# A change to a kernel

A Trainium2 kernel in raw Bass. Each change is traced through the code before it is run; then its result is given, and at the end why.

## The inputs

From the reference program:

~~~python
D_MODEL = 1024
BATCH = 1
SEQ = 512
DEPTH = 2
N_A_LAYERS = DEPTH // 2
N_B_LAYERS = DEPTH - N_A_LAYERS
SSM_GROUP = 16
SSM_GROUPS = D_MODEL // SSM_GROUP
SSM_STATE = 64
SSM_CHUNK = 128
DT_MIN = 1e-3
DT_MAX = 1e-1
HEAD_DIM = 64
N_HEADS = D_MODEL // HEAD_DIM
N_KV_HEADS = N_HEADS // 4
GQA_GROUP = N_HEADS // N_KV_HEADS
WINDOW = 128
ATTN_BLOCK = 128
ROPE_THETA = 500000.0
ROT_DIM = HEAD_DIM // 4
D_FF = 4 * D_MODEL
PLE_DIM = 256
RMS_EPS = 1e-6
NEG_INF = -1e30
RET_HEADS = 8
RET_DK = 64
RET_DV = 128
RET_CHUNK = 128
CONV_W = 1024
CONV_K = 3
MLA_HEADS = 8
MLA_NOPE = 128
MLA_ROPE = 64
MLA_DV = 128
Q_LORA = 384
KV_LORA = 256
ROPE_BASE = 10000.0
EPS = 1e-6
N_EVEN = (DEPTH + 1) // 2
N_ODD = DEPTH // 2
RET_QK = RET_HEADS * RET_DK
RET_V = RET_HEADS * RET_DV
EVEN_SPLITS = (RET_QK, RET_QK, RET_V, RET_V, CONV_W, CONV_W, CONV_W, CONV_W)
EVEN_IN = sum(EVEN_SPLITS)
EVEN_MIX = RET_V + CONV_W
MLA_QK = MLA_NOPE + MLA_ROPE
MLA_V = MLA_HEADS * MLA_DV
def setup_inputs(seed=0):
    out = dict(first_inputs(seed))
    for name, value in second_inputs(seed + 1).items():
        if name != "x":
            out[name + "_2"] = value
    return out
def setup_inputs(seed=0):
    import zlib
    import numpy as np
    out = dict(_drawn_inputs(seed))
    spreads = {}
    factors = {'norm_mix': 3.442,
     'ssm_lambda_re': 8.0,
     'kv_norm': 5.161,
     'attn_sinks': 3.323,
     'norm_ple': 8.0,
     'post_norm_2': 2.852,
     'even_conv_b_2': 8.0,
     'ret_gn_2': 5.016,
     'q_a_norm_2': 8.0,
     'kv_a_norm_2': 4.708}
    for name, (base, spread) in spreads.items():
        noise = np.random.default_rng([zlib.crc32(name.encode()), seed]).standard_normal(out[name].shape)
        drawn = base * np.exp(spread * noise) if base else spread * noise
        out[name] = __import__('jax').numpy.asarray(drawn.astype(out[name].dtype))
    for name, factor in factors.items():
        out[name] = (out[name] * factor).astype(out[name].dtype)
    return out
~~~

## The kernel

This version passes the check below. Parts that the changes do not touch are left out, as marked.

~~~python
from contextlib import ExitStack
import numpy as np
import concourse.bass as bass
from concourse import mybir
F32 = mybir.dt.float32
FR = mybir.dt.float32r
I32 = mybir.dt.int32
ALU = mybir.AluOpType
ACT = mybir.ActivationFunctionType
AX_X = mybir.AxisListType.X
P = 128
TOK = 512
D = 1024
KT = D // P
FF = 4 * D
CHUNKS = FF // D
PLE = 256
EPS = 1e-6
NEG = -1e30
GR, GH, NST = 64, 16, 64
ST = P // GH
NC = TOK // ST
SG = 8
NSL = GR // SG
W8 = SG * P
HD, NKV, GQA, WIN = 64, 4, 4, 128
NB = TOK // P
RH, RDK = 8, 64
MH, MN, MR = 8, 128, 64
QL, KL = 384, 256
RING = 4
LEAD = RING - 1
PHASES = [
    ("proj0", 2, 4), ("glu", 16, 1),
    *[(f"{k}0_{c}", 8, 1) for k, c in (("up", 0), ("up", 1), ("down", 0), ("up", 2), ("down", 1), ("up", 3), ("down", 2), ("down", 3))],
# ... lines 36 to 39 left out
N_OUT = {"eout": 8}
# ... lines 41 to 45 left out
NS = _s
assert NS % RING == 0
XT = {}
# ... lines 49 to 54 left out
CC = {}
# ... lines 56 to 60 left out
NCC = _c
GC = {}
# ... lines 63 to 67 left out
NGC = _c
TWO_PI = 2 * np.pi
ROUND = 12582912.0
PI_A = 6.28125
PI_B = float(np.float32(np.round((TWO_PI - PI_A) * 2**20) / 2**20))
PI_C = float(TWO_PI - PI_A - PI_B)
PI_IN = 3.1415925
class Chain:
    def __init__(self, eng, sem):
        self.eng, self.sem, self.n, self.at = eng, sem, 0, None
    def now(self):
        return self.n if self.at is None else self.n + self.at[0] * self.at[1]
    def link(self, ins):
        ins.then_inc(self.sem, 1)
        self.n += 1
        self.eng.wait_ge(self.sem, self.now())
    def each(self, i, per):
        self.at, self.first = (i, per), self.n
    def done(self, count):
        assert self.n - self.first == self.at[1], (self.n - self.first, self.at[1])
        self.n, self.at = self.first + self.at[1] * count, None
def program(nc, a):
    with ExitStack() as top:
        def sem(name):
            return top.enter_context(nc.semaphore(name))
        def area(stack, name, shape, dt=F32):
            return stack.enter_context(nc.sbuf_tensor(name, shape, dt))
        ps = top.enter_context(nc.psum_tensor("ps", [P, 8, 512], F32))
        NRM, SX, SY, SZ = 4, 5, 6, 7
# ... lines 97 to 99 left out
        with ExitStack() as s5:
# ... lines 101 to 114 left out
            E = area(s5, "E", [P, SG, P])
            ET = area(s5, "ET", [P, SG, P])
            G = area(s5, "G", [P, 2, SG * P])
            Wc = area(s5, "Wc", [P, GR, NC])
            Wsn = area(s5, "Wsn", [P, GR, NC])
            T = area(s5, "T", [P, ST * GH, GR])
            S = area(s5, "S", [P, GR, NC])
# ... lines 122 to 138 left out
        cols = area(main, "cols", [P, 64])
        X = {}
        def pair(stack, name, tiles=KT):
            X[name] = (area(stack, name + "h", [P, tiles, TOK], FR), area(stack, name + "l", [P, tiles, TOK], FR))
        pair(main, "A")
        with ExitStack() as st:
# ... lines 145 to 150 left out
            with ExitStack() as st2:
# ... lines 152 to 154 left out
                v1 = area(st2, "v1", [P, NB, 256])
                rope1 = area(st2, "rope1", [P, 2, TOK])
                msk1 = area(st2, "msk1", [P, 3, 256])
                sm1 = area(st2, "sm1", [P, 2, 2, 256])
                pt1 = area(st2, "pt1", [P, 2, 512])
            with ExitStack() as st2:
                q2 = area(st2, "q2", [P, 4, TOK])
                k2 = area(st2, "k2", [P, 4, TOK])
                v2 = area(st2, "v2", [P, NB, D])
                sgr = area(st2, "sgr", [P, KT, TOK])
            with ExitStack() as st2:
                ybuf = area(st2, "ybuf", [P, KT, TOK])
        with ExitStack() as st2:
            for k in ("C",):
                area(st2, "pad_c", [P, 2 * KT * TOK])
            area(st2, "pad_b", [P, 3 * KT * TOK])
            rmask = area(st2, "rmask", [P, RH, P])
            xi = area(st2, "xi", [P, 4, P])
            cu = area(st2, "cu", [P, TOK + 2])
            cy = area(st2, "cy", [P, TOK])
        with ExitStack() as st:
            qn = area(st, "qn", [P, MH, TOK])
            kn = area(st, "kn", [P, MH, TOK])
            qr = area(st, "qr", [P, 4, TOK])
            kr = area(st, "kr", [P, TOK])
            v3 = area(st, "v3", [P, NB, D])
            sg3 = area(st, "sg3", [P, KT, TOK])
            cm = area(st, "cm", [P, TOK])
            sm3 = area(st, "sm3", [P, 2, TOK])
        with ExitStack() as st:
            ybuf3 = area(st, "ybuf3", [P, KT, TOK])
        ysc = nc.dram_tensor("ysc", [NSL, P, 512], F32, kind="Internal").ap()
# ... lines 187 to 200 left out
        rope_done = sem("rope_done")
# ... lines 202 to 214 left out
        sc_ps, sc_out, p_ready, pt_ps, pt_ready, o_ps, o_out = (sem(n) for n in ("sc_ps", "sc_out", "p_ready", "pt_ps", "pt_ready", "o_ps", "o_out"))
        rk_ps, rs_ps, rk_sb, rs_sb, rkv_ps, rpv, r_ps, r_out = (
            sem(n) for n in ("rk_ps", "rs_ps", "rk_sb", "rs_sb", "rkv_ps", "rpv", "r_ps", "r_out"))
        def C(name):
            return cst[:, CC[name]]
        def gain(name, m):
            return gp[:, GC[name].start + m:GC[name].start + m + 1]
        eps = C("eps")
        U1 = 8 * 2 * 2
        U3 = MH * NB
        MSCALE = float(MN + MR) ** -0.5
        LAT_K = {"qb": 3, "kvb": 2}
# ... lines 227 to 266 left out
        def _(pool):
            nc.gpsimd.memset(T[:, :, :], 0.0).then_inc(t_zero, 1)
            with pool.Fori(0, NS // RING) as i:
                for r in range(RING):
                    pool.wait_ge(hi_ready, RING * i + r + 1)
                    nc.gpsimd.tensor_tensor(wlo[:, r, :], raw[:, r, :], whi[:, r, :].bitcast(F32), ALU.subtract).then_inc(lo_ready, 1)
        @block.scalar
        def _(act):
# ... lines 275 to 278 left out
            act.wait_ge(in_lam, 16)
            nc.scalar.activation(tab[:, 0, :], lam[:, 2, :], ACT.Exp).then_inc(tabs, 1)
            act.wait_ge(in_x, 16)
            nc.scalar.activation(S[:, :, :], u[:, :, :], ACT.Square).then_inc(sq_x, 1)
# ... lines 283 to 286 left out
            ch.link(nc.scalar.activation(tab[:, 7, :], tab[:, 4, :], ACT.Abs))
            nc.scalar.activation(tab[:, 8, :], tab[:, 7, :], ACT.Sin, bias=C("halfpi"), scale=-1.0).then_inc(tabs, 1)
            act.wait_ge(ss_ps, 1)
            nc.scalar.activation(ssum[:, 1, :], ps[:, NRM, 0:NC], ACT.Sqrt, bias=eps, scale=1.0 / D).then_inc(std_x, 1)
# ... lines 291 to 307 left out
            def split_strip(t, seg, slot=None, turn=None):
                if slot is None:
                    slot, turn = t % RING, t // RING + 1
                act.wait_ge(raw_in[slot], 16 * turn)
                if not isinstance(seg, int) or seg > 0:
                    act.wait_ge(seg_done, seg)
                nc.scalar.activation(whi[:, slot, :], raw[:, slot, :], ACT.Copy).then_inc(hi_ready, 1)
            def ahead(name, l):
                t = S0[name] + l + LEAD
                if t < NS:
                    split_strip(t, SEG0[name] + SEGS[name] * l)
            def ahead_loop(name, i, j):
                t = S0[name] + j + LEAD
                split_strip(None, SEG0[name] + SEGS[name] * j + SEGS[name] * RING * i, t % RING, t // RING + 1 + i)
            def answer(ins):
                ins.then_inc(to_dve, 1)
            def asked():
                got[0] += 1
                act.wait_ge(to_act, got[0])
            def high(dst, m, src, scale=None):
                if scale is None:
                    nc.scalar.activation(X[dst][0][:, m, :], src, ACT.Copy).then_inc(x_hi, 1)
                else:
                    nc.scalar.activation(X[dst][0][:, m, :], src, ACT.Copy, scale=scale).then_inc(x_hi, 1)
                xs[0] += 1
            def root(n):
                nrm[0] += 1
                act.wait_ge(nrm_ps, nrm[0])
                nc.scalar.activation(std[:, :], ps[:, NRM, :], ACT.Sqrt, bias=eps, scale=1.0 / n).then_inc(nrm_std, 1)
            for t in range(LEAD):
                split_strip(t, 0)
# ... lines 339 to 409 left out
            for j in range(2):
                act.wait_ge(vt_ps, j + 1)
                nc.scalar.copy(v1[:, :, j * P:(j + 1) * P], ps[:, NRM, :].rearrange("p (n d) -> p n d", n=NB)).then_inc(vt_done, 1)
            def exp1(un):
                b, q0 = un // 2 % 2, 16 * (un % 2)
                sink = gain("sink", un // 4 * 2 + b)
                asked()
                for n in range(2):
                    nc.scalar.activation(sm1[:, un % 2, n, :], sm1[:, un % 2, n, :], ACT.Exp, bias=cols[:, q0 + 4 + n:q0 + 5 + n],
                                         scale=float(HD) ** -0.5, accum_out=cols[:, q0 + 6 + n:q0 + 7 + n])
                answer(nc.scalar.activation(cols[:, q0 + 8:q0 + 10], cols[:, q0 + 4:q0 + 6], ACT.Exp, bias=sink))
            exp1(0)
            for un in range(U1):
                if un + 1 < U1:
                    exp1(un + 1)
                act.wait_ge(pt_ps, un + 1)
                nc.scalar.copy(pt1[:, un % 2, :], ps[:, 2 + un % 2, :]).then_inc(pt_ready, 1)
                if un % 4 == 1 and un > 4:
                    m = un // 4 - 1
# ... lines 429 to 455 left out
            def value(n, dst, m):
                act.wait_ge(vt_ps, n + 1)
                nc.scalar.copy(dst[:, :, m * P:(m + 1) * P], ps[:, SZ, :].rearrange("p (n d) -> p n d", n=NB)).then_inc(vt_done, 1)
            for m in range(8):
                ahead("even", 8 + m)
# ... lines 461 to 482 left out
            def post(name):
                for m in range(KT):
                    for l in ((2 * m, 2 * m + 1) if name == "eout" else (m,)):
                        ahead(name, l)
                    act.wait_ge(evac, OUT0[name] + m + 1)
                    answer(nc.scalar.activation(sq[:, :], (ybuf if name == "eout" else ybuf3)[:, m, :], ACT.Square))
                root(D)
            post("eout")
            act.dma_start(cm[:, :], a["cm"]).then_inc(in_cm, 16)
            for m in range(KT):
                asked()
# ... lines 494 to 517 left out
                    for m in range(4 * (l - 2), 4 * (l - 1)):
                        value(10 + m, v3, m)
            def exp3(un):
                n, q0 = (un % NB + 1) * P, 8 * (un % 2)
                asked()
                answer(nc.scalar.activation(sm3[:, un % 2, 0:n], sm3[:, un % 2, 0:n], ACT.Exp, bias=cols[:, q0 + 1:q0 + 2],
                                            scale=MSCALE, accum_out=cols[:, q0 + 2:q0 + 3]))
            exp3(0)
            for un in range(U3):
                n = (un % NB + 1) * P
                if un + 1 < U3:
                    exp3(un + 1)
                act.wait_ge(pt_ps, U1 + un + 1)
                nc.scalar.copy(ev[:, un % 2, 0:n], ps[:, 2 + un % 2, 0:n]).then_inc(pt_ready, 1)
                if un % NB == 1 and un > NB:
                    act.wait_ge(o_out, un // NB)
                    high("A", un // NB - 1, sg[:, :])
            act.wait_ge(o_out, MH)
# ... lines 536 to 539 left out
        def _(pe):
# ... lines 541 to 543 left out
            pe.wait_ge(ss_x, 1)
            nc.tensor.matmul(ps[:, NRM, 0:NC], blk[:, :], ssum[:, 0, :], start=True, stop=True).then_inc(ss_ps, 1)
            def second_turn(sl):
                pe.wait_ge(z_ready, sl + 1)
                if sl:
                    pe.wait_ge(s_ready, sl)
                nc.tensor.matmul(ps[:, SZ, :], C("permz"), z2[:, :], start=True, stop=True).then_inc(zp, 1)
            for sl in range(NSL):
                pe.wait_ge(e_ready, sl + 1)
# ... lines 553 to 560 left out
                        last = nc.tensor.transpose(ps[:, 2 + half, g * P:(g + 1) * P], E[:, 4 * half + g, :], C("ident"))
# ... lines 562 to 571 left out
                pe.wait_ge(v_sb, sl + 1)
                nc.tensor.matmul(ps[:, SY, :], C("permz"), vsb[:, :], start=True, stop=True).then_inc(vp, 1)
            second_turn(NSL - 1)
            pe.wait_ge(toep, 16 * ST)
# ... lines 576 to 587 left out
            def product(slot, k, bank, xh, xl, first, last):
                w = slice(k * P, (k + 1) * P)
                out = ps[:, bank, :]
                nc.tensor.matmul(out, whi[:, slot, w], xh, start=first, stop=False)
                nc.tensor.matmul(out, whi[:, slot, w], xl, start=False, stop=False)
                return nc.tensor.matmul(out, wlo[:, slot, w], xh, start=False, stop=last)
            def strip(name, l, j, x, xt, step=1):
                slot, bank = (S0[name] + j) % RING, (OUT0[name] + j) % RING
                pe.wait_ge(lo_ready, S0[name] + l + 1)
                pe.wait_ge(evac, OUT0[name] + l - RING + 1)
                for k in range(KT):
                    if j == 0:
                        pe.wait_ge(x_lo, xt + step * k + 1)
                    last = product(slot, k, bank, X[x][0][:, k, :], X[x][1][:, k, :], k == 0, k == KT - 1)
                last.then_inc(seg_done, 1)
            def strips(name, x, xt, step=1, n=8):
                with pe.Fori(0, n // RING) as i:
                    for j in range(RING):
                        strip(name, RING * i + j, j, x, xt, step)
            def short_strip(name, l, per, k_tiles, x, xt, x0=0):
                slot = (S0[name] + l) % RING
                pe.wait_ge(lo_ready, S0[name] + l + 1)
                for q in range(per):
                    o = OUT0[name] + per * l + q
                    if o >= RING:
                        pe.wait_ge(evac, o - RING + 1)
                    for k in range(k_tiles):
                        pe.wait_ge(x_lo, xt + x0 + k + 1)
                        last = product(slot, q * k_tiles + k, o % RING, X[x][0][:, x0 + k, :], X[x][1][:, x0 + k, :], k == 0, k == k_tiles - 1)
                    last.then_inc(seg_done, 1)
            def norm(src=None):
                nrm[0] += 1
                pe.wait_ge(ssq_ready, nrm[0])
                nc.tensor.matmul(ps[:, NRM, :], C("ones"), acc[:, :] if src is None else src, start=True, stop=True).then_inc(nrm_ps, 1)
            def mlp(layer):
                norm()
                for kind, c in (("up", 0), ("up", 1), ("down", 0), ("up", 2), ("down", 1), ("up", 3), ("down", 2), ("down", 3)):
                    if kind == "up":
                        strips(f"up{layer}_{c}", "B", XT[f"mlp{layer}"])
                    else:
                        strips(f"down{layer}_{c}", "AC"[c % 2], XT[f"hid{layer}_{c}"])
                norm()
                strips(f"gate{layer}", "B", XT[f"gate{layer}"])
            def partners(n, perm, src, bank):
                nc.tensor.matmul(ps[:, bank, :], C(perm), src, start=True, stop=True).then_inc(rope_ps, 1)
            def transposes(src, bank, n=NB):
                for k in range(n):
                    last = nc.tensor.transpose(ps[:, bank, k * P:(k + 1) * P], src[:, k * P:(k + 1) * P], C("ident"))
                return last
# ... lines 637 to 651 left out
            partners(2, "perm1", q1[:, 0, :], SZ)
            def scores1(un):
                m, b, r = un // 4, un // 2 % 2, slice(64 * (un // 2 % 2), 64 * (un // 2 % 2) + 64)
                pe.wait_ge(rope_done, 3 + m)
                if un >= 2:
                    pe.wait_ge(sc_out, un - 1)
                for k in range(2):
                    n = un % 2 * 2 + k
                    last = nc.tensor.matmul(ps[:, un % 2, k * 256:(k + 1) * 256], q1[r, m, n * P:(n + 1) * P],
                                            k1[r, m // 4, n * P:(n + 2) * P], start=True, stop=True)
                last.then_inc(sc_ps, 1)
            scores1(0)
            scores1(1)
            for un in range(U1):
                m, b = un // 4, un // 2 % 2
                r = slice(64 * b, 64 * b + 64)
                if un % 4 == 0 and m + 1 < KT:
                    pe.wait_ge(rope_done, 3 + m)
                    partners(3 + m, "perm1", q1[:, m + 1, :], SZ)
                pe.wait_ge(p_ready, un + 1)
                if un >= 2:
                    pe.wait_ge(pt_ready, un - 1)
                for k in range(4):
                    last = nc.tensor.transpose(ps[:, 2 + un % 2, k * P:(k + 1) * P], sm1[:, un % 2, k // 2, k % 2 * P:(k % 2 + 1) * P], C("ident"))
                last.then_inc(pt_ps, 1)
                if un + 2 < U1:
                    scores1(un + 2)
                pe.wait_ge(pt_ready, un + 1)
                if un == 0:
                    pe.wait_ge(vt_done, 2)
# ... lines 682 to 690 left out
                                                start=(kb == 0 or n == 0), stop=(kb == 1))
                if un % 4 == 3:
                    last.then_inc(o_ps, 1)
            strips("wo", "A", XT["o"])
            for l in range(2):
                short_strip("proj1", l, 4, 2, "C", XT["p1"])
            mlp(1)
# ... lines 698 to 700 left out
            def even(l):
                strip("even", l, l, "C", XT["even"])
            for m in range(8):
                even(8 + m)
                if m >= 2:
                    pe.wait_ge(rope_done, 10 + m - 1)
                partners(10 + m, "perm2", (q2 if m < 4 else k2)[:, m % 4, :], SX + m % 2)
                if m:
                    pe.wait_ge(evac, OUT0["even"] + 8 + m)
                    if m > 1:
                        pe.wait_ge(vt_done, 2 + m - 1)
                    transposes(ev[:, (m - 1) % 2, :], SZ).then_inc(vt_ps, 1)
            pe.wait_ge(evac, OUT0["even"] + 16)
            pe.wait_ge(vt_done, 2 + 7)
            transposes(ev[:, 1, :], SZ).then_inc(vt_ps, 1)
            with pe.Fori(0, 40 // RING) as i:
                for j in range(RING):
                    strip("even", 16 + RING * i + j, 16 + j, "C", XT["even"])
            pe.wait_ge(evac, OUT0["eout"])
            pe.wait_ge(rope_done, 18)
            pe.wait_ge(vt_done, 10)
            for jp in range(RH // 2):
# ... lines 723 to 780 left out
            for l in range(NSTR["kvb"]):
                short_strip("kvb", l, 4, 2, "A", XT["lat"], 3)
                if l >= 2:
                    for m in range(4 * (l - 2), 4 * (l - 1)):
                        pe.wait_ge(evac, OUT0["kvb"] + 8 + m + 1)
                        pe.wait_ge(vt_done, 10 + m)
                        transposes(ev[:, m % 2, :], SZ).then_inc(vt_ps, 1)
            for m in range(4):
                if m >= 1:
                    pe.wait_ge(rope_done, 18 + m)
                partners(19 + m, "perm2", qr[:, m, :], SX + m % 2)
            pe.wait_ge(evac, OUT0["oout"])
            def scores3(un):
                hh, n = un // NB, un % NB
                r = slice(64 * (hh % 2), 64 * (hh % 2) + 64)
                pe.wait_ge(rope_done, 19 + hh // 2 + 1)
                if un >= 2:
                    pe.wait_ge(sc_out, U1 + un - 1)
                keys, qs = (n + 1) * P, slice(n * P, (n + 1) * P)
                nc.tensor.matmul(ps[:, un % 2, 0:keys], qn[:, hh, qs], kn[:, hh, 0:keys], start=True, stop=False)
                nc.tensor.matmul(ps[:, un % 2, 0:keys], qr[r, hh // 2, qs], kr[r, 0:keys], start=False, stop=True).then_inc(sc_ps, 1)
            scores3(0)
            scores3(1)
            for un in range(U3):
                hh, n = un // NB, un % NB
                pe.wait_ge(p_ready, U1 + un + 1)
                if un >= 2:
                    pe.wait_ge(pt_ready, U1 + un - 1)
                transposes(sm3[:, un % 2, :], 2 + un % 2, n + 1).then_inc(pt_ps, 1)
                if un + 2 < U3:
                    scores3(un + 2)
                pe.wait_ge(pt_ready, U1 + un + 1)
                if un == 0:
                    pe.wait_ge(vt_done, 18)
# ... lines 815 to 818 left out
                                            start=(kb == 0), stop=(kb == n))
                if n == NB - 1:
                    last.then_inc(o_ps, 1)
            strips("oout", "A", XT["oo"])
            norm()
        @block.vector
        def _(dve):
            ch = Chain(dve, dve_ch)
            V = nc.vector
            asks, given, nrm, xs = [0], [0], [0], [0]
            def t(k):
                return tab[:, k, :]
            def over(x, axis, n):
                x = x.unsqueeze(axis)
                shape = list(x.shape)
                shape[axis] = n
                return x.to_broadcast(shape)
# ... lines 836 to 842 left out
            def reduce_angle(x, k):
                ch.link(V.tensor_scalar(k, x, 1.0 / TWO_PI, ROUND, ALU.mult, ALU.add))
                ch.link(V.tensor_scalar(k, k, ROUND, None, ALU.subtract))
                for part in (PI_A, PI_B, PI_C):
                    ch.link(V.scalar_tensor_tensor(x, k, -part, x, ALU.mult, ALU.add))
            reduce_angle(th, y)
            V.tensor_scalar(r, th, -PI_IN, PI_IN, ALU.max, ALU.min).then_inc(ang, 1)
            dve.wait_ge(sq_x, 1)
            V.tensor_reduce(ssum[:, 0, :], S[:, :, :].rearrange("p g c -> p c g"), AX_X, ALU.add).then_inc(ss_x, 1)
            dve.wait_ge(tabs, 2)
            dve.wait_ge(in_cst, 32)
# ... lines 854 to 870 left out
            def cmul(o_r, o_i, a_r, a_i, b_r, b_i, s1, s2):
                V.tensor_tensor(s1, a_r, b_r, ALU.mult)
                ch.link(V.tensor_tensor(s2, a_i, b_i, ALU.mult))
                ch.link(V.tensor_tensor(o_r, s1, s2, ALU.subtract))
                V.tensor_tensor(s1, a_r, b_i, ALU.mult)
                ch.link(V.tensor_tensor(s2, a_i, b_r, ALU.mult))
                ch.link(V.tensor_tensor(o_i, s1, s2, ALU.add))
# ... lines 878 to 893 left out
            def square_turn():
                ch.link(V.tensor_tensor(dt, w_r, w_i, ALU.mult))
                V.tensor_tensor(t1, w_r, w_r, ALU.mult)
                ch.link(V.tensor_tensor(t2, w_i, w_i, ALU.mult))
                V.tensor_tensor(w_r, t1, t2, ALU.subtract)
                ch.link(V.tensor_scalar(w_i, dt, 2.0, None, ALU.mult))
# ... lines 900 to 917 left out
            def per_group(x):
                return over(x, 2, GH)
            def by_group(x):
                return x.rearrange("p (g h) -> p g h", h=GH)
# ... lines 922 to 930 left out
            def matrices(out, tr, pw, pi, first, x, z, gs, op):
                def pws(p):
                    return over(p[:, first:first + ST, gs].rearrange("p r g -> p g r"), 3, GH)
                def mat(x):
                    return over(x[:, gs, :], 2, ST)
                def cols4(x):
                    return x.rearrange("p (g r h) -> p g r h", r=ST, h=GH)
                V.tensor_tensor(cols4(out), pws(pw), mat(x), ALU.mult)
                ch.link(V.tensor_tensor(cols4(tr), pws(pi), mat(z), ALU.mult))
                return V.tensor_tensor(out, out, tr, op)
# ... lines 941 to 943 left out
                def gc(x):
                    return x.rearrange("p (g c) -> p g c", g=SG)
# ... lines 946 to 983 left out
            def ask(ins):
                ins.then_inc(to_act, 1)
                asks[0] += 1
            def answered():
                given[0] += 1
                dve.wait_ge(to_dve, given[0])
            def out_ready(name, o, ends=1):
                dve.wait_ge(seg_done, SEG0[name] + ends * (o + 1))
            def bank(name, o):
                return ps[:, (OUT0[name] + o) % RING, :]
            def low(dst, m, src, g=None):
                xs[0] += 1
                dve.wait_ge(x_hi, xs[0])
                hi, lo = X[dst][0][:, m, :].bitcast(F32), X[dst][1][:, m, :]
                if g is None:
                    V.tensor_tensor(lo, src, hi, ALU.subtract).then_inc(x_lo, 1)
                else:
                    V.scalar_tensor_tensor(lo, src, g, hi, ALU.mult, ALU.subtract).then_inc(x_lo, 1)
            adds = [0]
            def start_sum():
                V.memset(acc[:, :], 0.0).then_inc(acc_add, 1)
                adds[0] += 1
            def add_square(last):
                dve.wait_ge(acc_add, adds[0])
                V.tensor_tensor(acc[:, :], acc[:, :], sq[:, :], ALU.add).then_inc(ssq_ready if last else acc_add, 1)
                adds[0] += not last
            def root():
                nrm[0] += 1
                dve.wait_ge(nrm_std, nrm[0])
                ch.link(V.reciprocal(rstd[:, :], std[:, :]))
            def scaled(name, o, dst, ends=1):
                out_ready(name, o, ends)
                V.tensor_tensor(dst, bank(name, o), rstd[:, :], ALU.mult).then_inc(evac, 1)
            def rotate(n, src, dst, part_bank, cos, sin, s1, s2):
                V.tensor_tensor(s1, src, cos, ALU.mult)
                dve.wait_ge(rope_ps, n + 1)
                ch.link(V.tensor_tensor(s2, part_bank, sin, ALU.mult))
                V.tensor_tensor(dst, s1, s2, ALU.add).then_inc(rope_done, 1)
            dve.wait_ge(in_p, 16)
            for k in range(2):
# ... lines 1024 to 1049 left out
            def mlp(layer):
                root()
                for kind, c in (("up", 0), ("up", 1), ("down", 0), ("up", 2), ("down", 1), ("up", 3), ("down", 2), ("down", 3)):
                    name = f"{kind}{layer}_{c}"
                    if kind == "up":
                        x = X["AC"[c % 2]]
                        with dve.Fori(0, 8 // RING) as i:
                            for j in range(RING):
                                o = RING * i + j
                                dve.wait_ge(seg_done, SEG0[name] + o + 1)
                                V.scalar_tensor_tensor(ev[:, 0, :], bank(name, j), 0.0, rstd[:, :], ALU.max, ALU.mult).then_inc(evac, 1)
                                dve.wait_ge(x_hi, xs[0] + o + 1)
                                V.tensor_tensor(x[1][:, o, :], sg[:, :], x[0][:, o, :].bitcast(F32), ALU.subtract).then_inc(x_lo, 1)
                        xs[0] += 8
                    elif c < CHUNKS - 1:
                        with dve.Fori(0, 8 // RING) as i:
                            for j in range(RING):
                                o = RING * i + j
                                dve.wait_ge(seg_done, SEG0[name] + o + 1)
                                V.tensor_tensor(h[:, o, :], bank(name, j), h[:, o, :], ALU.add).then_inc(evac, 1)
                    else:
                        dve.wait_ge(evac, OUT0[name])
                        start_sum()
                        for m in range(KT):
                            out_ready(name, m)
                            V.tensor_tensor(h[:, m, :], bank(name, m), h[:, m, :], ALU.add).then_inc(evac, 1)
                            dve.wait_ge(evac, OUT0[name] + m + 1)
                            low("B", m, h[:, m, :], gain(f"ple{layer}", m))
# ... lines 1078 to 1106 left out
            for j in range(2):
                rotate(j, kv1[:, j, :], k1[:, j, P:], ps[:, SX + j, :], rc, rs, ev[:, 0, :], ev[:, 1, :])
                dve.wait_ge(rope_done, j + 1)
            def rotate_q(m):
                rotate(2 + m, q1[:, m, :], q1[:, m, :], ps[:, SZ, :], rc, rs, ev[:, 0, :], ev[:, 1, :])
            def masked_max(un):
                q0 = 16 * (un % 2)
                mx, mm, ng = cols[:, q0:q0 + 2], cols[:, q0 + 2:q0 + 4], cols[:, q0 + 4:q0 + 6]
                msk = msk1[:, 0:2, :] if un % 2 == 0 else msk1[:, 1:3, :]
                dve.wait_ge(sc_ps, un + 1)
                V.tensor_tensor(sm1[:, un % 2, :, :], ps[:, un % 2, :].rearrange("p (n k) -> p n k", n=2), msk, ALU.add).then_inc(sc_out, 1)
                dve.wait_ge(sc_out, un + 1)
                ch.link(V.tensor_reduce(mx, sm1[:, un % 2, :, :], AX_X, ALU.max))
                ch.link(V.tensor_scalar(mm, mx, float(HD) ** -0.5, gain("sink", un // 4 * 2 + un // 2 % 2), ALU.mult, ALU.max))
                ask(V.tensor_scalar(ng, mm, -1.0, None, ALU.mult))
            def normed(un):
                q0 = 16 * (un % 2)
                rsum, es, dn, rc_ = (cols[:, q0 + k:q0 + k + 2] for k in (6, 8, 10, 12))
                answered()
                ch.link(V.tensor_tensor(dn, rsum, es, ALU.add))
                ch.link(V.reciprocal(rc_, dn))
                V.tensor_scalar(sm1[:, un % 2, 0, :], sm1[:, un % 2, 0, :], rc_[:, 0:1], None, ALU.mult)
                V.tensor_scalar(sm1[:, un % 2, 1, :], sm1[:, un % 2, 1, :], rc_[:, 1:2], None, ALU.mult).then_inc(p_ready, 1)
            rotate_q(0)
            masked_max(0)
            for un in range(U1):
                if un % 4 == 1 and un // 4 + 1 < KT:
                    dve.wait_ge(rope_done, 3 + un // 4)
                    rotate_q(un // 4 + 1)
                if un + 1 < U1:
                    if un >= 1:
                        dve.wait_ge(pt_ps, un)
                    masked_max(un + 1)
                normed(un)
                if un % 4 == 1 and un > 4:
                    low("A", un // 4 - 1, ps[:, SX + (un // 4 - 1) % 2, :])
            low("A", KT - 1, ps[:, SX + (KT - 1) % 2, :])
            start_sum()
            for m in range(KT):
                out_ready("wo", m)
                V.tensor_tensor(h[:, m, :], bank("wo", m), h[:, m, :], ALU.add).then_inc(evac, 1)
                dve.wait_ge(evac, OUT0["wo"] + m + 1)
                low("B", m, h[:, m, :], gain("mlp1", m))
# ... lines 1150 to 1169 left out
            for m in range(8):
# ... lines 1171 to 1176 left out
                rotate(10 + m, qk, qk, ps[:, SX + m % 2, :], rcos[:, :], rsin[:, :], acc[:, :], cy[:, :])
                dve.wait_ge(rope_done, 10 + m + 1)
            for m in range(8):
                if m < 2:
# ... lines 1181 to 1203 left out
            def by_chunk(x):
                return x.rearrange("p (n k) -> p n k", n=NB)
            dve.wait_ge(in_rt, 32)
            dve.wait_ge(x_lo, xs[0])
            for jp in range(RH // 2):
# ... lines 1209 to 1216 left out
                for b in range(2):
                    dve.wait_ge(rs_ps, 2 * jp + b + 1)
                    V.tensor_tensor(by_chunk(ev[:, b, :]), by_chunk(ps[:, b, :]), over(rmask[:, 2 * jp + b, :], 1, NB), ALU.mult).then_inc(rs_sb, 1)
                dve.wait_ge(rkv_ps, jp + 1)
                ch.link(V.tensor_copy(acc[:, P:2 * P], ps[:, SY, 0:P]))
# ... lines 1222 to 1278 left out
            rotate(18, kr[:, :], kr[:, :], ps[:, SX, :], rcos[:, :], rsin[:, :], ev[:, 0, :], ev[:, 1, :])
            dve.wait_ge(rope_done, 19)
            for o in range(12):
                scaled("qb", o, qn[:, o, :] if o < 8 else qr[:, o - 8, :])
# ... lines 1283 to 1292 left out
            for m in range(4):
                rotate(19 + m, qr[:, m, :], qr[:, m, :], ps[:, SX + m % 2, :], rcos[:, :], rsin[:, :], sq[:, :], sg[:, :])
                dve.wait_ge(rope_done, 20 + m)
            dve.wait_ge(in_cm, 16)
            def masked_max3(un):
                n, q0 = (un % NB + 1) * P, 8 * (un % 2)
                dve.wait_ge(sc_ps, U1 + un + 1)
                V.tensor_tensor(sm3[:, un % 2, 0:n], ps[:, un % 2, 0:n], cm[:, TOK - n:TOK], ALU.add).then_inc(sc_out, 1)
                dve.wait_ge(sc_out, U1 + un + 1)
                ch.link(V.tensor_reduce(cols[:, q0:q0 + 1], sm3[:, un % 2, 0:n], AX_X, ALU.max))
                ask(V.tensor_scalar(cols[:, q0 + 1:q0 + 2], cols[:, q0:q0 + 1], -MSCALE, None, ALU.mult))
            def normed3(un):
                n, q0 = (un % NB + 1) * P, 8 * (un % 2)
                answered()
                ch.link(V.reciprocal(cols[:, q0 + 3:q0 + 4], cols[:, q0 + 2:q0 + 3]))
                V.tensor_scalar(sm3[:, un % 2, 0:n], sm3[:, un % 2, 0:n], cols[:, q0 + 3:q0 + 4], None, ALU.mult).then_inc(p_ready, 1)
            def gated(hh):
                dve.wait_ge(o_ps, KT + hh + 1)
                V.tensor_tensor(sg[:, :], ps[:, SX + hh % 2, :], sg3[:, hh, :], ALU.mult).then_inc(o_out, 1)
                dve.wait_ge(o_out, hh + 1)
                low("A", hh, sg[:, :])
            masked_max3(0)
            for un in range(U3):
                if un + 1 < U3:
                    if un >= 1:
                        dve.wait_ge(pt_ps, U1 + un)
                    masked_max3(un + 1)
                normed3(un)
                if un % NB == 1 and un > NB:
                    gated(un // NB - 1)
# ... lines 1323 to 1352 left out
    rmask = np.where(rel[:, None, :] >= 0, np.exp(lg[None, :, None] * np.maximum(rel, 0)[:, None, :]), 0.0) * RDK ** -0.5
# ... lines 1354 to 1364 left out
    cm = np.zeros((P, TOK), f)
# ... lines 1366 to 1370 left out
def strips_of(w, k_tiles=KT):
    K, M = w.shape
    per = KT // k_tiles
    b = w.reshape(k_tiles, P, M // P // per, per, P).transpose(2, 1, 3, 0, 4).reshape(M // P // per, P, per * k_tiles * P)
    return b if b.shape[2] == D else np.concatenate([b, np.zeros(b.shape[:2] + (D - b.shape[2],), w.dtype)], 2)
def layouts(v):
# ... lines 1377 to 1402 left out
    w["oout"] = strips_of(v["odd_w_out_2"][0])
    def cols(x):
        return x.reshape(-1, P).T
    g = {"mix1": v["norm_mix"][1], "kvn": v["kv_norm"], "mlp0": v["norm_mlp"][0], "mlp1": v["norm_mlp"][1], "ple0": v["norm_ple"][0],
# ... lines 1407 to 1419 left out
    return consts | {
        "w": np.concatenate([w[n] for n, _, _ in PHASES]), "gp": gpack, "lam": lam, "bc": bcp, "d16": d16,
        "gch": np.tile(v["norm_mix"][0].reshape(GR, GH).T, (ST, 1)),
# ... lines 1423 to 1427 left out
def kernel(**inputs):
    import concourse.bacc as bacc
    from concourse.bass_utils import run_bass_kernel_spmd as run
    arrays = {k: np.ascontiguousarray(x) for k, x in layouts({k: np.asarray(x) for k, x in inputs.items()}).items()}
    nc = bacc.Bacc("TRN2", target_bir_lowering=False, num_devices=1)
    a = {k: nc.dram_tensor("in_" + k, x.shape, mybir.dt.from_np(x.dtype), kind="ExternalInput").ap() for k, x in arrays.items()}
    a["out"] = nc.dram_tensor("out", (KT, P, TOK), F32, kind="ExternalOutput").ap()
    program(nc, a)
    arrays = {"in_" + k: x for k, x in arrays.items()}
    got = run(nc, [arrays], core_ids=[0]).results[0]["out"]
    return np.ascontiguousarray(got.reshape(D, TOK).T)[None]
~~~

## The check

Each version is built for the chip and then run in the instruction-level simulator with its race detector on. The run must end, and the outputs must be finite and agree with the reference within bounds. A version can fail by a data race, a semaphore race, a deadlock, NaN or inf, wrong values, a read of memory that it has not written, or a refusal by the build. The simulator fills memory that was never written with NaN and refuses most reads of bytes that still belong to an earlier tile.

## Change 1, to the kernel above

~~~diff
--- before.py
+++ after.py
@@ -29,6 +29,7 @@
 MH, MN, MR = 8, 128, 64
 QL, KL = 384, 256
 RING = 4
+SLOTS = 4
 LEAD = RING - 1
 PHASES = [
     ("proj0", 2, 4), ("glu", 16, 1),
@@ -155,23 +156,23 @@
                 v1 = area(st2, "v1", [P, NB, 256])
                 rope1 = area(st2, "rope1", [P, 2, TOK])
                 msk1 = area(st2, "msk1", [P, 3, 256])
-                sm1 = area(st2, "sm1", [P, 2, 2, 256])
+                sm1 = area(st2, "sm1", [P, SLOTS, 2, 256])
                 pt1 = area(st2, "pt1", [P, 2, 512])
             with ExitStack() as st2:
                 q2 = area(st2, "q2", [P, 4, TOK])
                 k2 = area(st2, "k2", [P, 4, TOK])
                 v2 = area(st2, "v2", [P, NB, D])
                 sgr = area(st2, "sgr", [P, KT, TOK])
+                cu = area(st2, "cu", [P, TOK + 2])
+                cy = area(st2, "cy", [P, TOK])
             with ExitStack() as st2:
                 ybuf = area(st2, "ybuf", [P, KT, TOK])
         with ExitStack() as st2:
             for k in ("C",):
                 area(st2, "pad_c", [P, 2 * KT * TOK])
-            area(st2, "pad_b", [P, 3 * KT * TOK])
+            area(st2, "pad_b", [P, 3 * KT * TOK + SLOTS * TOK // 2 + 8])
             rmask = area(st2, "rmask", [P, RH, P])
             xi = area(st2, "xi", [P, 4, P])
-            cu = area(st2, "cu", [P, TOK + 2])
-            cy = area(st2, "cy", [P, TOK])
         with ExitStack() as st:
             qn = area(st, "qn", [P, MH, TOK])
             kn = area(st, "kn", [P, MH, TOK])
@@ -180,7 +181,7 @@
             v3 = area(st, "v3", [P, NB, D])
             sg3 = area(st, "sg3", [P, KT, TOK])
             cm = area(st, "cm", [P, TOK])
-            sm3 = area(st, "sm3", [P, 2, TOK])
+            sm3 = area(st, "sm3", [P, SLOTS, TOK])
         with ExitStack() as st:
             ybuf3 = area(st, "ybuf3", [P, KT, TOK])
         ysc = nc.dram_tensor("ysc", [NSL, P, 512], F32, kind="Internal").ap()
@@ -411,17 +412,18 @@
                 act.wait_ge(vt_ps, j + 1)
                 nc.scalar.copy(v1[:, :, j * P:(j + 1) * P], ps[:, NRM, :].rearrange("p (n d) -> p n d", n=NB)).then_inc(vt_done, 1)
             def exp1(un):
-                b, q0 = un // 2 % 2, 16 * (un % 2)
+                b, q0 = un // 2 % 2, 16 * (un % SLOTS)
                 sink = gain("sink", un // 4 * 2 + b)
                 asked()
                 for n in range(2):
-                    nc.scalar.activation(sm1[:, un % 2, n, :], sm1[:, un % 2, n, :], ACT.Exp, bias=cols[:, q0 + 4 + n:q0 + 5 + n],
+                    nc.scalar.activation(sm1[:, un % SLOTS, n, :], sm1[:, un % SLOTS, n, :], ACT.Exp, bias=cols[:, q0 + 4 + n:q0 + 5 + n],
                                          scale=float(HD) ** -0.5, accum_out=cols[:, q0 + 6 + n:q0 + 7 + n])
                 answer(nc.scalar.activation(cols[:, q0 + 8:q0 + 10], cols[:, q0 + 4:q0 + 6], ACT.Exp, bias=sink))
             exp1(0)
+            exp1(1)
             for un in range(U1):
-                if un + 1 < U1:
-                    exp1(un + 1)
+                if un + 2 < U1:
+                    exp1(un + 2)
                 act.wait_ge(pt_ps, un + 1)
                 nc.scalar.copy(pt1[:, un % 2, :], ps[:, 2 + un % 2, :]).then_inc(pt_ready, 1)
                 if un % 4 == 1 and un > 4:
@@ -518,15 +520,16 @@
                     for m in range(4 * (l - 2), 4 * (l - 1)):
                         value(10 + m, v3, m)
             def exp3(un):
-                n, q0 = (un % NB + 1) * P, 8 * (un % 2)
+                n, q0 = (un % NB + 1) * P, 8 * (un % SLOTS)
                 asked()
-                answer(nc.scalar.activation(sm3[:, un % 2, 0:n], sm3[:, un % 2, 0:n], ACT.Exp, bias=cols[:, q0 + 1:q0 + 2],
+                answer(nc.scalar.activation(sm3[:, un % SLOTS, 0:n], sm3[:, un % SLOTS, 0:n], ACT.Exp, bias=cols[:, q0 + 1:q0 + 2],
                                             scale=MSCALE, accum_out=cols[:, q0 + 2:q0 + 3]))
             exp3(0)
+            exp3(1)
             for un in range(U3):
                 n = (un % NB + 1) * P
-                if un + 1 < U3:
-                    exp3(un + 1)
+                if un + 2 < U3:
+                    exp3(un + 2)
                 act.wait_ge(pt_ps, U1 + un + 1)
                 nc.scalar.copy(ev[:, un % 2, 0:n], ps[:, 2 + un % 2, 0:n]).then_inc(pt_ready, 1)
                 if un % NB == 1 and un > NB:
@@ -660,22 +663,9 @@
                     last = nc.tensor.matmul(ps[:, un % 2, k * 256:(k + 1) * 256], q1[r, m, n * P:(n + 1) * P],
                                             k1[r, m // 4, n * P:(n + 2) * P], start=True, stop=True)
                 last.then_inc(sc_ps, 1)
-            scores1(0)
-            scores1(1)
-            for un in range(U1):
+            def values1(un):
                 m, b = un // 4, un // 2 % 2
                 r = slice(64 * b, 64 * b + 64)
-                if un % 4 == 0 and m + 1 < KT:
-                    pe.wait_ge(rope_done, 3 + m)
-                    partners(3 + m, "perm1", q1[:, m + 1, :], SZ)
-                pe.wait_ge(p_ready, un + 1)
-                if un >= 2:
-                    pe.wait_ge(pt_ready, un - 1)
-                for k in range(4):
-                    last = nc.tensor.transpose(ps[:, 2 + un % 2, k * P:(k + 1) * P], sm1[:, un % 2, k // 2, k % 2 * P:(k % 2 + 1) * P], C("ident"))
-                last.then_inc(pt_ps, 1)
-                if un + 2 < U1:
-                    scores1(un + 2)
                 pe.wait_ge(pt_ready, un + 1)
                 if un == 0:
                     pe.wait_ge(vt_done, 2)
@@ -691,6 +681,24 @@
                                                 start=(kb == 0 or n == 0), stop=(kb == 1))
                 if un % 4 == 3:
                     last.then_inc(o_ps, 1)
+            for un in range(3):
+                scores1(un)
+            for un in range(U1):
+                m = un // 4
+                if un % 4 == 0 and m + 1 < KT:
+                    pe.wait_ge(rope_done, 3 + m)
+                    partners(3 + m, "perm1", q1[:, m + 1, :], SZ)
+                pe.wait_ge(p_ready, un + 1)
+                if un >= 2:
+                    pe.wait_ge(pt_ready, un - 1)
+                for k in range(4):
+                    last = nc.tensor.transpose(ps[:, 2 + un % 2, k * P:(k + 1) * P], sm1[:, un % SLOTS, k // 2, k % 2 * P:(k % 2 + 1) * P], C("ident"))
+                last.then_inc(pt_ps, 1)
+                if un + 3 < U1:
+                    scores1(un + 3)
+                if un:
+                    values1(un - 1)
+            values1(U1 - 1)
             strips("wo", "A", XT["o"])
             for l in range(2):
                 short_strip("proj1", l, 4, 2, "C", XT["p1"])
@@ -799,16 +807,8 @@
                 keys, qs = (n + 1) * P, slice(n * P, (n + 1) * P)
                 nc.tensor.matmul(ps[:, un % 2, 0:keys], qn[:, hh, qs], kn[:, hh, 0:keys], start=True, stop=False)
                 nc.tensor.matmul(ps[:, un % 2, 0:keys], qr[r, hh // 2, qs], kr[r, 0:keys], start=False, stop=True).then_inc(sc_ps, 1)
-            scores3(0)
-            scores3(1)
-            for un in range(U3):
+            def values3(un):
                 hh, n = un // NB, un % NB
-                pe.wait_ge(p_ready, U1 + un + 1)
-                if un >= 2:
-                    pe.wait_ge(pt_ready, U1 + un - 1)
-                transposes(sm3[:, un % 2, :], 2 + un % 2, n + 1).then_inc(pt_ps, 1)
-                if un + 2 < U3:
-                    scores3(un + 2)
                 pe.wait_ge(pt_ready, U1 + un + 1)
                 if un == 0:
                     pe.wait_ge(vt_done, 18)
@@ -819,6 +819,18 @@
                                             start=(kb == 0), stop=(kb == n))
                 if n == NB - 1:
                     last.then_inc(o_ps, 1)
+            for un in range(3):
+                scores3(un)
+            for un in range(U3):
+                pe.wait_ge(p_ready, U1 + un + 1)
+                if un >= 2:
+                    pe.wait_ge(pt_ready, U1 + un - 1)
+                transposes(sm3[:, un % SLOTS, :], 2 + un % 2, un % NB + 1).then_inc(pt_ps, 1)
+                if un + 3 < U3:
+                    scores3(un + 3)
+                if un:
+                    values3(un - 1)
+            values3(U3 - 1)
             strips("oout", "A", XT["oo"])
             norm()
         @block.vector
@@ -1110,33 +1122,34 @@
             def rotate_q(m):
                 rotate(2 + m, q1[:, m, :], q1[:, m, :], ps[:, SZ, :], rc, rs, ev[:, 0, :], ev[:, 1, :])
             def masked_max(un):
-                q0 = 16 * (un % 2)
+                q0 = 16 * (un % SLOTS)
                 mx, mm, ng = cols[:, q0:q0 + 2], cols[:, q0 + 2:q0 + 4], cols[:, q0 + 4:q0 + 6]
                 msk = msk1[:, 0:2, :] if un % 2 == 0 else msk1[:, 1:3, :]
                 dve.wait_ge(sc_ps, un + 1)
-                V.tensor_tensor(sm1[:, un % 2, :, :], ps[:, un % 2, :].rearrange("p (n k) -> p n k", n=2), msk, ALU.add).then_inc(sc_out, 1)
+                V.tensor_tensor(sm1[:, un % SLOTS, :, :], ps[:, un % 2, :].rearrange("p (n k) -> p n k", n=2), msk, ALU.add).then_inc(sc_out, 1)
                 dve.wait_ge(sc_out, un + 1)
-                ch.link(V.tensor_reduce(mx, sm1[:, un % 2, :, :], AX_X, ALU.max))
+                ch.link(V.tensor_reduce(mx, sm1[:, un % SLOTS, :, :], AX_X, ALU.max))
                 ch.link(V.tensor_scalar(mm, mx, float(HD) ** -0.5, gain("sink", un // 4 * 2 + un // 2 % 2), ALU.mult, ALU.max))
                 ask(V.tensor_scalar(ng, mm, -1.0, None, ALU.mult))
             def normed(un):
-                q0 = 16 * (un % 2)
+                q0 = 16 * (un % SLOTS)
                 rsum, es, dn, rc_ = (cols[:, q0 + k:q0 + k + 2] for k in (6, 8, 10, 12))
                 answered()
                 ch.link(V.tensor_tensor(dn, rsum, es, ALU.add))
                 ch.link(V.reciprocal(rc_, dn))
-                V.tensor_scalar(sm1[:, un % 2, 0, :], sm1[:, un % 2, 0, :], rc_[:, 0:1], None, ALU.mult)
-                V.tensor_scalar(sm1[:, un % 2, 1, :], sm1[:, un % 2, 1, :], rc_[:, 1:2], None, ALU.mult).then_inc(p_ready, 1)
+                V.tensor_scalar(sm1[:, un % SLOTS, 0, :], sm1[:, un % SLOTS, 0, :], rc_[:, 0:1], None, ALU.mult)
+                V.tensor_scalar(sm1[:, un % SLOTS, 1, :], sm1[:, un % SLOTS, 1, :], rc_[:, 1:2], None, ALU.mult).then_inc(p_ready, 1)
             rotate_q(0)
             masked_max(0)
+            masked_max(1)
             for un in range(U1):
                 if un % 4 == 1 and un // 4 + 1 < KT:
                     dve.wait_ge(rope_done, 3 + un // 4)
                     rotate_q(un // 4 + 1)
-                if un + 1 < U1:
-                    if un >= 1:
-                        dve.wait_ge(pt_ps, un)
-                    masked_max(un + 1)
+                if un + 2 < U1:
+                    if un + 2 >= SLOTS:
+                        dve.wait_ge(pt_ps, un + 3 - SLOTS)
+                    masked_max(un + 2)
                 normed(un)
                 if un % 4 == 1 and un > 4:
                     low("A", un // 4 - 1, ps[:, SX + (un // 4 - 1) % 2, :])
@@ -1295,28 +1308,29 @@
                 dve.wait_ge(rope_done, 20 + m)
             dve.wait_ge(in_cm, 16)
             def masked_max3(un):
-                n, q0 = (un % NB + 1) * P, 8 * (un % 2)
+                n, q0 = (un % NB + 1) * P, 8 * (un % SLOTS)
                 dve.wait_ge(sc_ps, U1 + un + 1)
-                V.tensor_tensor(sm3[:, un % 2, 0:n], ps[:, un % 2, 0:n], cm[:, TOK - n:TOK], ALU.add).then_inc(sc_out, 1)
+                V.tensor_tensor(sm3[:, un % SLOTS, 0:n], ps[:, un % 2, 0:n], cm[:, TOK - n:TOK], ALU.add).then_inc(sc_out, 1)
                 dve.wait_ge(sc_out, U1 + un + 1)
-                ch.link(V.tensor_reduce(cols[:, q0:q0 + 1], sm3[:, un % 2, 0:n], AX_X, ALU.max))
+                ch.link(V.tensor_reduce(cols[:, q0:q0 + 1], sm3[:, un % SLOTS, 0:n], AX_X, ALU.max))
                 ask(V.tensor_scalar(cols[:, q0 + 1:q0 + 2], cols[:, q0:q0 + 1], -MSCALE, None, ALU.mult))
             def normed3(un):
-                n, q0 = (un % NB + 1) * P, 8 * (un % 2)
+                n, q0 = (un % NB + 1) * P, 8 * (un % SLOTS)
                 answered()
                 ch.link(V.reciprocal(cols[:, q0 + 3:q0 + 4], cols[:, q0 + 2:q0 + 3]))
-                V.tensor_scalar(sm3[:, un % 2, 0:n], sm3[:, un % 2, 0:n], cols[:, q0 + 3:q0 + 4], None, ALU.mult).then_inc(p_ready, 1)
+                V.tensor_scalar(sm3[:, un % SLOTS, 0:n], sm3[:, un % SLOTS, 0:n], cols[:, q0 + 3:q0 + 4], None, ALU.mult).then_inc(p_ready, 1)
             def gated(hh):
                 dve.wait_ge(o_ps, KT + hh + 1)
                 V.tensor_tensor(sg[:, :], ps[:, SX + hh % 2, :], sg3[:, hh, :], ALU.mult).then_inc(o_out, 1)
                 dve.wait_ge(o_out, hh + 1)
                 low("A", hh, sg[:, :])
             masked_max3(0)
+            masked_max3(1)
             for un in range(U3):
-                if un + 1 < U3:
-                    if un >= 1:
-                        dve.wait_ge(pt_ps, U1 + un)
-                    masked_max3(un + 1)
+                if un + 2 < U3:
+                    if un + 2 >= SLOTS:
+                        dve.wait_ge(pt_ps, U1 + un + 3 - SLOTS)
+                    masked_max3(un + 2)
                 normed3(un)
                 if un % NB == 1 and un > NB:
                     gated(un // NB - 1)
~~~

### Trace

1. Hunks in order.
- A `SLOTS = 4` constant.
- `sm1` grows from 2 to 4 slots. `cu` and `cy` move behind `sgr`, `pad_b` grows by `SLOTS * TOK // 2 + 8`, and `sm3` grows to 4 slots.
- ACT: `exp1` and `exp3` use `un % SLOTS` and run two units ahead.
- PE: three scores are primed, `scores(un + 3)` follows `transposes(un)`, and the value products become `values1` and `values3`, run one unit late.
- DVE: `masked_max` and `masked_max3` run two units ahead. They wait on `pt_ps`, and `cols` offsets use four slots.

2. Space behind `sgr`. In floats per partition, `q2` 2048, `k2` 2048, `v2` 4096 and `sgr` 4096 sum to 12288, which is the old `3 * KT * TOK`. New `cu` takes 514 and `cy` 512, 1026 in all. `pad_b` grows by 1024 + 8 = 1032. If `cu` is padded to 32 bytes it takes 520, and 520 + 512 = 1032, so `rmask` starts no earlier than the end of `cy`. The tail was 1032 and upward for `cu` and `cy` behind `rmask` and `xi`; now it stands before them. The total is unchanged.

3. Does the larger `sm1` push `pt1` over `rmask`? `sm1` adds 2 * 2 * 256 = 1024. The printed part from `v1` on is 1024 + 1024 + 768 + 2048 + 1024. The sizes on lines 152 to 154 are left out. If the old stack ended within the 12288 of `pad_b`, the new one ends by 13312, below 13320 where `rmask` now starts. Printed indices (`q1` of 8 tiles, `k1` of 2 by 640) fit that.

4. `sm3`: 4096 + 4096 + 2048 + 512 + 4096 + 4096 + 512 = 19456, plus 2048 = 21504. `rmask` begins at 8192 + 13320 = 21512 from the same base. The added slots lie over `cu` and `cy`, which are scratch of the even layer. Nothing printed touches `cu` or `cy` in the last attention.

5. `cu` now shares bytes with `pt1`. Are its pad columns written before attention 1 and then lost? The writer of `cu` is in left-out lines. The only memset in the printed pool block is that of `T`. The printed use of `cy` is `rotate(10 + m, ...)`, scratch written before it is read, after attention 1. No fault can be shown.

6. `cols` is `[P, 64]`. At slot 3, `q0 = 48` and `rc_` is columns 60 and 61. In the last attention `q0` reaches 24, with column 27 last. Both fit, and slots do not overlap.

7. `sm1` slot reuse. `masked_max(un + 2)` overwrites the slot of unit `un - 2`, and needs `pt_ps >= un - 1`. The code waits `un + 3 - SLOTS` = `un - 1`. Trips:
- `un = 0`, `1`: units 2 and 3 take fresh slots with no wait.
- `un = 2`: unit 4 into slot 0 waits for 1, transposes of unit 0.
- `un = 29`: unit 31 into slot 3 waits for 28, transposes of unit 27.

The same wait covers `rc_`, since the transposes followed `p_ready` of that unit. ACT's reads of that slot were answered before `normed`.

8. Score banks. `scores1(un)` waits `sc_out >= un - 1`, the mask add of unit `un - 2` in the same bank. `scores1(2)` wants 1, which `masked_max(0)` gives. At PE trip `un`, `scores1(un + 3)` wants `un + 2`, given by `masked_max(un + 1)`, in DVE trip `un - 1`. The bank is drained before it is rewritten, so no two engines meet there.

9. Transpose banks and `pt1`. `transposes(un)` writes bank `2 + un % 2` after `pt_ready >= un - 1`, the copy of unit `un - 2`. ACT then overwrites `pt1[:, un % 2, :]` after `pt_ps >= un + 1`. Can `values1(un - 2)` still be reading it? It sits in PE trip `un - 1`, ahead of `transposes(un)`. The Trainium skill's TensorE page states that MATMULs start and complete in program order, and a transpose is a MATMUL, so the increment implies that read is over. For `un = 31`, `values1(29)` is in trip 30. The depth of two is just enough. `ev` in the last attention has the same order with `values3`.

10. Cycle at the start? PE: scores 0, 1, 2, the last after mask 0; then `partners(3)`, then `p_ready` 1. DVE: masks 0, 1, 2 and `normed(0)`, needing `sc_ps` 3 and answer 1. ACT: `exp1(0)`, `exp1(1)`, `exp1(2)`, then `pt_ps` 1. All asks come before `normed(0)`, so it proceeds. At a middle trip 8, mask 10 needs `scores1(10)`, issued in PE trip 7 after `p_ready` 8, from DVE trip 7. PE trip 7 does `values1(6)` only after those scores, on ACT copy 6, whose prior `exp1(8)` needs mask 8 of DVE trip 6. It is acyclic. The last asks are 31 in trip 29, and the guards `un + 2 < U1` and `un + 3 < U1` agree at 32 units.

11. Rope crossing. `scores1(4)` is in PE trip 1 and waits `rope_done >= 4`. DVE trip 1 runs `rotate_q(1)` before mask 3, and its partner product was issued in PE trip 0. Mask 3 uses scores from PE trip 0. Next, `partners` for `m = 2` in trip 4 waits 4, so bank SZ is free. For `m = 7`, `scores1(28)` in PE trip 25 waits 10, set in DVE trip 25.

12. Output crossing. ACT at `un = 5` takes head pair 0 after `o_ps` 1, from `values1(3)` in PE trip 4, ahead of `transposes(5)`. DVE's `low` for it follows `normed(5)`, and ACT's `high` needs nothing later. In the last attention, `gated(0)` at trip 5 wants `o_ps` `KT + 1`, from `values3(3)` in PE trip 4; that needs copy 3, ACT trip 3. The left-out waits for bank reuse now run one trip later, with `low` for pair `m - 2` in DVE trip `4m - 3`, well before PE trip `4m + 1`. The final `values1(U1 - 1)` and `values3(U3 - 1)` precede `strips`, so the last `o_ps` is given.

13. Widths in the last attention. With `SLOTS = NB = 4`, each slot keeps one width, and `transposes(..., un % NB + 1)` reads exactly the columns written. `masked_max3(un + 2)` waits `U1 + un - 1`, as in step 7. `sc_out` and `pt_ready` counts carry the `U1` base. No unwritten columns are read.

14. Weighing: no printed line shows a race, a cycle or a stale read. The riskiest access is ACT's write of `pt1`/`ev` slot `un % 2` against the delayed value products, closed by `act.wait_ge(pt_ps, un + 1)` and PE order. The residue is the left-out placement and the writer of `cu`. The forecast is a pass.

Verdict before the run: it passes the check (chance of passing: 84 in 100).

### Result

The version passed the check.

## Why change 1 passed

A near version read memory that it had not written, or went out of bounds:

~~~text
RuntimeError: Attempt to read data for sbuf tensor rmask (id: 70) accessed memory that's potentially conflicting with
  - pt1 (line 95, 
~~~

From that version to this one:

~~~diff
--- before.py
+++ after.py
@@ -164,4 +164,6 @@
                 v2 = area(st2, "v2", [P, NB, D])
                 sgr = area(st2, "sgr", [P, KT, TOK])
+                cu = area(st2, "cu", [P, TOK + 2])
+                cy = area(st2, "cy", [P, TOK])
             with ExitStack() as st2:
                 ybuf = area(st2, "ybuf", [P, KT, TOK])
@@ -169,9 +171,7 @@
             for k in ("C",):
                 area(st2, "pad_c", [P, 2 * KT * TOK])
-            area(st2, "pad_b", [P, 3 * KT * TOK])
+            area(st2, "pad_b", [P, 3 * KT * TOK + SLOTS * TOK // 2 + 8])
             rmask = area(st2, "rmask", [P, RH, P])
             xi = area(st2, "xi", [P, 4, P])
-            cu = area(st2, "cu", [P, TOK + 2])
-            cy = area(st2, "cy", [P, TOK])
         with ExitStack() as st:
             qn = area(st, "qn", [P, MH, TOK])
~~~

The change breaks most easily in space. `sm1 = area(st2, "sm1", [P, SLOTS, 2, 256])` has 2048 floats per partition where the old one had 1024, so `pt1`, allocated behind it, moves up by 1024. `rmask` is allocated in another stack and kept clear of it only by padding.

The near version kept `area(st2, "pad_b", [P, 3 * KT * TOK])`, 12288 floats. The simulator refused a read of `rmask` as potentially conflicting with `pt1`. The message names that pair, and the growth of `sm1` accounts for the overlap it reports, though the sizes allocated before `v1` are left out of the printed code.

Here `pad_b` has `3 * KT * TOK + SLOTS * TOK // 2 + 8`, 13320 floats. That is 1032 more, at least the 1024 by which `pt1` moved, so a `pt1` that ended below the old `rmask` ends below the new one.

The same line keeps `rmask` behind `cu` and `cy`, which now follow `sgr`. Their sizes sum to 514 + 512 = 1026 floats after 12288, and to 520 + 512 = 1032 with `cu` padded to 32 bytes as in step 2. It also clears the larger `sm3`: that ends at 21504 floats, against 8192 + 13320 = 21512 for `rmask`, if both stacks start at one base.

The rule, that most reads of bytes still belonging to another tensor are refused, comes from the check and the message. The pass says nothing certain about a chip.

The trace in hindsight. The forecast was right. Step 3 decided the space question: 1024 floats of growth against 1032 of padding. The last step nevertheless names the `pt1`/`ev` overwrite as the riskiest access, while the near run points to the placement of `rmask`.

The "total is unchanged" of step 2 holds only under its padding of `cu` to 520 floats; unpadded, the total grows by 6.

Step 3 rested on left-out allocations before `v1`, step 5 on the unseen writer of `cu`, and step 12 on the unseen waits for reuse of the output banks. The pass settles all three for the simulator. The order of the value products against the copies into `pt1`, in step 9, recounts correctly; no near run without it was made (not run).

To carry over. When a buffer gets more slots in a kernel that places another stack's tensors by padding, compare the growth in floats with the growth of the pad, for every stack that overlies the padded range.
